# Two-layer transformer trunk with two attention branches, dense and expert FFN

A Trainium2 kernel in raw Bass, and a series of changes to it. Each change is traced through the code, then its result is given.

The kernel runs two mixer layers, the first followed by a dense feed-forward and the second by a routed expert feed-forward, over 256 tokens of width 1024. The sync engine streams weights into four ring slots, and the tensor engine multiplies and transposes into eight PSUM banks. The scalar and vector engines evacuate the banks into SBUF views of `mix`, `h` and `x`, and the pool engine computes the reciprocal norms. Two Python planners, `Banks` and `Slots`, number the fills and drains of the bank tiles and the loads and frees of the ring slots ahead of time. The engines then wait for those numbers on `filled`, `drained`, `loaded` and `freed`, with single-purpose semaphores such as `low_sq` and `exp_done` ordering the remaining steps.

## The inputs

The reference program's inputs, by name, type and shape:

~~~text
x: float32 [1, 256, 1024]
attn_norm: float32 [2, 1024]
w_in: float32 [2, 1024, 4256]
moba_q_norm: float32 [2, 64]
moba_k_norm: float32 [2, 64]
mla_cq_norm: float32 [2, 384]
w_uq: float32 [2, 384, 768]
mla_ckv_norm: float32 [2, 256]
w_ukv: float32 [2, 256, 1024]
mla_q_norm: float32 [2, 96]
mla_k_norm: float32 [2, 96]
w_branch_a: float32 [2, 512, 1024]
w_branch_b: float32 [2, 512, 1024]
w_out: float32 [2, 1024, 1024]
ffn_norm: float32 [2, 1024]
dense_w_gate_up: float32 [1, 1024, 5632]
dense_w_down: float32 [1, 2816, 1024]
router_w: float32 [1, 1024, 8]
expert_w_gate_up: float32 [1, 8, 1024, 5632]
expert_w_down: float32 [1, 8, 2816, 1024]
~~~

## The kernel

This version passes the check below. Parts that the changes do not touch are left out, as marked.

~~~python
import math
from contextlib import ExitStack
import numpy as np
import concourse.bass as bass
from concourse import mybir
F32 = mybir.dt.float32
I32 = mybir.dt.int32
ALU = mybir.AluOpType
ACT = mybir.ActivationFunctionType
AX_X = mybir.AxisListType.X
P = 128
D = 1024
T = 256
NT = T // P
DT = D // P
DEPTH = 2
EPS = 1e-6
NEG = -1e30
THETA = 500000.0
HEADS = 8
A_DIM, A_ROT = 64, 16
B_NOPE, B_ROT, B_V = 64, 32, 64
B_DIM = B_NOPE + B_ROT
WIDTH = HEADS * A_DIM
Q_RANK, KV_RANK = 384, 256
LOW = Q_RANK + KV_RANK + B_ROT
OFF_Q, OFF_K, OFF_V, OFF_LOW = 0, WIDTH, 2 * WIDTH, 3 * WIDTH
OFF_GATE = OFF_LOW + LOW
DFF = 2816
GROUP = 256
NGROUP = DFF // GROUP
NFT = DFF // P
NEXP, TOPK = 8, 2
CAP = 96
PASSES = -(-T // CAP)
ITEMS = NEXP * PASSES
SLOTS = 4
SLOT = 3 * GROUP * DT
CONST = {}
# ... lines 40 to 45 left out
NCONST = _at
def constants():
    c = np.zeros((P, NCONST), np.float32)
    def put(name, a):
        c[:, CONST[name][0]:CONST[name][1]] = a
# ... lines 51 to 67 left out
class Tile:
    def __init__(self, bank, fill, free, done):
        self.bank, self.fill, self.free, self.done = bank, fill, free, done
    def at(self, i, fills, drains):
        return Tile(self.bank, i * fills + self.fill, i * drains + self.free, i * drains + self.done)
class Banks:
    def __init__(self, n):
        self.fills, self.drains, self.turn = [0] * n, [0] * n, 0
    def use(self, bank, evacs=1):
        t = Tile(bank, self.fills[bank] + 1, self.drains[bank], self.drains[bank] + evacs)
        self.fills[bank] += 1
        self.drains[bank] += evacs
        return t
    def turns(self, n=8, evacs=1):
        self.turn = (self.turn + 1) % n
        return self.use(self.turn, evacs)
class Slots:
    def __init__(self, n):
        self.frees, self.loads = [0] * n, [0] * n
        self.last = [None] * n
    def use(self, slot, dmas, tile_key=None):
        before = self.last[slot]
        self.loads[slot] += 16 * dmas
        if tile_key is None:
            self.frees[slot] += 1
            self.last[slot] = self.frees[slot]
        else:
            self.last[slot] = tile_key
        return slot, before, self.loads[slot]
def trunk(nc, a, out):
    banks, slots = Banks(8), Slots(SLOTS)
    MIX = ["low", "q", "k", "v", "up", "g0", "g1", "g2", "g3", "bra", "brb", "wo0", "wo1"]
    MIX_DMAS = {"up": 2}
    MIX_LAST = {"low": ("ckv", 1), "q": ("q", 1), "k": ("k", 1), "v": ("v", 1), "up": ("ukv", 1, 1),
                "g0": ("gate", 1), "g1": ("gate", 3), "g2": ("gate", 5), "g3": ("gate", 7),
                "bra": ("br", DT - 1), "brb": ("br", DT - 1), "wo0": None, "wo1": ("wo", 1, 1)}
    chunk, tile = {}, {}
    def plan_norm(n):
        for dp in range(DT // 2):
            tile["hT", n, dp] = banks.turns(8, 2)
    def plan_mixer(l):
        for j, name in enumerate(MIX):
            chunk[l, name] = slots.use(
                j % SLOTS, MIX_DMAS.get(name, 1), MIX_LAST[name] and (MIX_LAST[name][0], l, *MIX_LAST[name][1:]))
        plan_norm(2 * l)
        for t in range(NT):
            tile["cq", l, t] = banks.turns()
            tile["ckv", l, t] = banks.turns()
        for name in "qkv":
            for t in range(NT):
                tile[name, l, t] = banks.turns()
        for j, evacs in enumerate((2, 1, 2)):
            tile["lowT", l, j] = banks.turns(8, evacs)
        for t in range(NT):
            for half in range(2):
                tile["uq", l, t, half] = banks.turns()
        for t in range(NT):
            for half in range(2):
                tile["ukv", l, t, half] = banks.turns(8, 2)
        for hp in range(4):
            tile["aT", l, hp] = banks.turns()
        banks.turn = 3
        tile["s", l, 0] = banks.turns(4)
        for k in range(16):
            if k + 1 < 16:
                tile["s", l, k + 1] = banks.turns(4)
            tile["pT", l, k] = banks.turns(4)
            if k % 2 == 0:
                tile["gate", l, k // 2] = banks.use(4 + k // 2 % 2)
            if k in (6, 7):
                for h in range(4 * (k - 6), 4 * (k - 6) + 4):
                    tile["bT", l, h] = banks.turns(4)
            if k % 4 == 0:
                tile["y", l, k // 4] = banks.use(6 + k // 4 % 2)
            if k == 10:
                for j in range(2):
                    tile["yT", l, 0, j] = banks.turns(4)
        for j in range(2):
            tile["yT", l, 1, j] = banks.turns(4)
        for m in range(DT):
            tile["br", l, m] = banks.turns(6)
        for t in range(NT):
            for half in range(2):
                tile["wo", l, t, half] = banks.turns(8)
        plan_norm(2 * l + 1)
    plan_mixer(0)
    DENSE_TURNS = NGROUP // 2
    DENSE_SLOTS = (1, 2)
    dense_chunk = {}
    DENSE_FREES = [slots.frees[s] for s in DENSE_SLOTS]
    for s in range(2):
        dense_chunk[s] = slots.use(DENSE_SLOTS[s], 3)
        for _ in range(DENSE_TURNS - 1):
            slots.use(DENSE_SLOTS[s], 3)
    dense_chunk[2] = slots.use(DENSE_SLOTS[0], 3, ("dense", 1, 1))
    dense_gu = {}
    for s in range(4):
        dense_gu[s] = banks.use(s)
        for _ in range(DENSE_TURNS - 1):
            banks.use(s)
    for s in range(2):
        dense_gu[4 + s] = banks.use(s)
    for t in range(NT):
        for half in range(2):
            tile["dense", t, half] = banks.use(4 + 2 * t + half)
    plan_mixer(1)
    tile["route"] = banks.use(0)
    tile["rank"] = banks.use(1, 1)
    EXP_SLOTS = [(1, 2, 3, 0)[j % 4] for j in range(NGROUP)]
    frees0 = list(slots.frees)
    exp_chunk = [slots.use(s, 3, None if j < NGROUP - 1 else "last") for j, s in enumerate(EXP_SLOTS)]
    EXP_USES = [EXP_SLOTS.count(s) for s in range(SLOTS)]
    EXP_FREES = [x - y for x, y in zip(slots.frees, frees0)]
    exp_tile = {}
    tile["gather0"] = [banks.use(2, 4), banks.use(3, 4)]
    base_fills, base_drains = list(banks.fills), list(banks.drains)
    for ft in range(NFT):
        exp_tile["gu", ft] = banks.use(ft % 2)
    exp_tile["yT", 0], exp_tile["yT", 1] = banks.use(4), banks.use(5)
    exp_tile["y", 0], exp_tile["y", 1] = banks.use(6), banks.use(7)
    exp_tile["selT",] = banks.use(3)
    SCATTER_BANKS = (6, 7, 2, 3)
    for j, b in enumerate(SCATTER_BANKS):
        exp_tile["scatter", j] = banks.use(b)
    exp_tile["gather", 0], exp_tile["gather", 1] = banks.use(2, 4), banks.use(3, 4)
    EXP_FILLS = [x - y for x, y in zip(banks.fills, base_fills)]
    EXP_DRAINS = [x - y for x, y in zip(banks.drains, base_drains)]
    def item_tile(i, *key):
        t = exp_tile[key]
        return t.at(i, EXP_FILLS[t.bank], EXP_DRAINS[t.bank])
    with ExitStack() as ctx:
        def sb(name, shape, dt=F32):
            return ctx.enter_context(nc.sbuf_tensor(name, shape, dt))
        def sem(name):
            return ctx.enter_context(nc.semaphore(name))
        ps = [ctx.enter_context(nc.psum_tensor(f"ps{b}", [P, 512], F32)) for b in range(8)]
# ... lines 204 to 213 left out
        half_neg = sb("half_neg", [P, 16])
        mix = sb("mix", [P, 20224])
        n_items = sb("n_items", [1, 1], I32)
        def con(name):
            return cst[:, CONST[name][0]:CONST[name][1]]
# ... lines 219 to 228 left out
        def part(n):
            top[0] += n
            return top[0] - n
        o_low = part(2 * NT * WIDTH + 2 * 3 * P)
        low = mix[:, o_low:o_low + NT * LOW].rearrange("p (t c) -> p t c", t=NT)
        lowT = mix[:, o_low + NT * LOW:o_low + NT * LOW + 5 * T].rearrange("p (r c) -> p r c", r=5)
        y = mix[:, o_low:o_low + 2 * NT * WIDTH].rearrange("p (b t c) -> p b t c", b=2, t=NT)
        o_gate = part(2 * DT * T)
        gate = mix[:, o_gate:o_gate + 2 * DT * T].rearrange("p (m c) -> p m c", m=2 * DT)
        sq = [mix[:, o_gate + w * NT * HEADS * B_DIM:o_gate + (w + 1) * NT * HEADS * B_DIM] for w in range(2)]
        o_qka = part(2 * NT * WIDTH)
        qk_a = mix[:, o_qka:o_qka + 2 * NT * WIDTH].rearrange("p (w t c) -> p w t c", w=2, t=NT)
        yT = mix[:, o_qka:o_qka + 8 * T].rearrange("p (m c) -> p m c", m=8)
        o_v = part(2 * NT * WIDTH)
        v = mix[:, o_v:o_v + 2 * NT * WIDTH].rearrange("p (b t c) -> p b t c", b=2, t=NT)
        o_qkb = part(2 * NT * HEADS * B_DIM)
        qk_b = mix[:, o_qkb:o_qkb + 2 * NT * HEADS * B_DIM].rearrange("p (w t c) -> p w t c", w=2, t=NT)
        o_ta = part(4 * 4 * P)
        qkT_a = mix[:, o_ta:o_ta + 4 * 4 * P].rearrange("p (g c) -> p g c", g=4)
        o_tb = part(HEADS * 4 * P)
        qkT_b = mix[:, o_tb:o_tb + HEADS * 4 * P].rearrange("p (g c) -> p g c", g=HEADS)
        merged = mix[:, o_tb:o_tb + DT * T].rearrange("p (m c) -> p m c", m=DT)
        prod = mix[:, o_tb + DT * T:o_tb + DT * T + 4 * T].rearrange("p (b c) -> p b c", b=2)
        hflat = h[:, :, :].rearrange("p t c -> p (t c)")
        sc = hflat[:, 0:768].rearrange("p (b c) -> p b c", b=2)
        pr = hflat[:, 768:1536].rearrange("p (b c) -> p b c", b=2)
        rot_tmp = hflat[:, 1536:2048]
        pT = mix[:, o_low + 2 * NT * WIDTH:o_low + 2 * NT * WIDTH + 2 * 3 * P].rearrange("p (b c) -> p b c", b=2)
        assert top[0] <= 20224, top[0]
        top[0] = 0
        o = part(2 * T)
        sg = mix[:, o:o + 2 * T].rearrange("p (b c) -> p b c", b=2)
        o = part(2 * T)
        hff = mix[:, o:o + 2 * T].rearrange("p (b c) -> p b c", b=2)
        o = part(NT * CAP)
        sel = mix[:, o:o + NT * CAP].rearrange("p (t c) -> p t c", t=NT)
        o = part(NT * CAP)
        selg = mix[:, o:o + NT * CAP].rearrange("p (t c) -> p t c", t=NT)
        o = part(DT * CAP)
        hsel = mix[:, o:o + DT * CAP].rearrange("p (m c) -> p m c", m=DT)
        o = part(DT * CAP)
        yTe = mix[:, o:o + DT * CAP].rearrange("p (m c) -> p m c", m=DT)
        o = part(D)
        ye = mix[0:CAP, o:o + D]
        o = part(T)
        selT = mix[0:CAP, o:o + T]
        o = part(4 * (ITEMS + 2))
        route = mix[:, o:o + 4 * (ITEMS + 2)].rearrange("p (q i) -> p q i", q=4)
        o = part(8)
        stage, stage_g = mix[:, o:o + 4], mix[:, o + 4:o + 8]
        o = part(16 * 8)
        r16 = [mix[:, o + 16 * j:o + 16 * j + 16].rearrange("p (t e) -> p t e", t=NT) for j in range(8)]
        o = part(2 * 128)
        r128 = [mix[:, o + 128 * j:o + 128 * j + 128].rearrange("p (t e j) -> p t e j", t=NT, e=NEXP) for j in range(2)]
        o = part(16)
        r2 = [mix[:, o + 2 * j:o + 2 * j + 2] for j in range(8)]
        loaded = [sem(f"slot{s}_loaded") for s in range(SLOTS)]
        freed = [sem(f"slot{s}_freed") for s in range(SLOTS)]
        filled = [sem(f"bank{b}_filled") for b in range(8)]
        drained = [sem(f"bank{b}_drained") for b in range(8)]
        x_in = sem("x_in")
        const_in = sem("const_in")
        gain_in = sem("gain_in")
        half_set = sem("half_set")
        gcol_set = sem("gcol_set")
        norm_sq = sem("norm_sq")
        norm_ms = sem("norm_ms")
        norm_rstd = sem("norm_rstd")
        h_scaled = sem("h_scaled")
        low_sq = sem("low_sq")
        low_ms = sem("low_ms")
        low_rstd = sem("low_rstd")
        low_scaled = sem("low_scaled")
        kr_placed = sem("kr_placed")
        kb_copied = sem("kb_copied")
        sq_ready = sem("sq_ready")
        sq_used = sem("sq_used")
        head_ms = sem("head_ms")
        head_rstd = sem("head_rstd")
        qk_normed = sem("qk_normed")
        max_ready = sem("max_ready")
        exp_done = sem("exp_done")
        pv_done = sem("pv_done")
        gate_copied = sem("gate_copied")
        gate_ready = sem("gate_ready")
# ... lines 314 to 326 left out
        def view(b, *shape):
            n = math.prod(shape)
            flat = ps[b][:, 0:n]
            return flat if len(shape) == 1 else flat.rearrange("p (a c) -> p a c", a=shape[0])
        def w_view(slot, kts, cols, at=0):
            return ring[slot][:, at:at + kts * cols].rearrange("p (k c) -> p k c", k=kts)
        GU = DT * GROUP
        def ffn_views(slot):
            return (w_view(slot, DT, GROUP), w_view(slot, DT, GROUP, GU), w_view(slot, GROUP // P, D, 2 * GU))
        G0 = {"attn": 0, "ffn": DT, "cq": 2 * DT, "ckv": 2 * DT + 3}
        GL = 2 * DT + 5
        def gain(l, name, j):
            c = l * GL + G0[name] + j
            return gcol[:, c:c + 1]
        GAIN_ROW_DMAS = 4 * DEPTH
        block = ctx.enter_context(nc.Block())
        @block.sync
        def _(sp):
            def rows(ap):
                return ap.rearrange("(k p) c -> p k c", p=P)
            def until_free(slot, before):
                if isinstance(before, int):
                    sp.wait_ge(freed[slot], before)
                elif before is not None:
                    sp.wait_ge(filled[tile[before].bank], tile[before].fill)
            def load_mixer(l, names):
                w_in = a["w_in"][l]
                for name in names:
                    slot, before, _ = chunk[l, name]
                    until_free(slot, before)
                    if name == "up":
                        n = 3 * HEADS * B_DIM
                        parts = [(w_view(slot, 3, HEADS * B_DIM), rows(a["w_uq"][l])),
                                 (w_view(slot, 2, D, n), rows(a["w_ukv"][l]))]
                    elif name[:2] == "br":
                        w = a["w_branch_a"] if name == "bra" else a["w_branch_b"]
                        parts = [(w_view(slot, 4, D), rows(w[l]))]
                    elif name[:2] == "wo":
                        j = int(name[2])
                        parts = [(w_view(slot, 4, D), rows(a["w_out"][l, j * WIDTH:(j + 1) * WIDTH, :]))]
                    else:
                        at, n = {"low": (OFF_LOW, LOW), "q": (OFF_Q, WIDTH), "k": (OFF_K, WIDTH),
                                 "v": (OFF_V, WIDTH)}.get(name) or (OFF_GATE + WIDTH * int(name[1]), WIDTH)
                        parts = [(w_view(slot, DT, n), rows(w_in[:, at:at + n]))]
                    for dst, src in parts:
                        sp.dma_start(dst, src).then_inc(loaded[slot], 16)
            def load_group(slot, gate_up, down, j):
                for dst, src in zip(ffn_views(slot), (gate_up[:, bass.ds(j, GROUP)], gate_up[:, bass.ds(j + DFF, GROUP)],
                                                      down[bass.ds(j, GROUP), :])):
                    sp.dma_start(dst, rows(src)).then_inc(loaded[slot], 16)
            sp.dma_start(x[:, :, :], a["x"][0].rearrange("(t p) c -> p t c", p=P)).then_inc(x_in, 16)
            load_mixer(0, MIX)
            gu, dn = a["dense_w_gate_up"][0], a["dense_w_down"][0]
            for s in range(2):
                slot, before, _ = dense_chunk[s]
                until_free(slot, before)
                load_group(slot, gu, dn, s * GROUP)
            with sp.Fori(1, DENSE_TURNS) as i:
                for s in range(2):
                    slot = dense_chunk[s][0]
                    sp.wait_ge(freed[slot], i + DENSE_FREES[s])
                    load_group(slot, gu, dn, (2 * i + s) * GROUP)
            slot, before, _ = dense_chunk[2]
            until_free(slot, before)
            load_group(slot, gu, dn, (NGROUP - 1) * GROUP)
            load_mixer(1, MIX)
            def load_experts(k):
                with sp.Fori(0 if k else 1, NEXP) as e:
                    load_expert(e, e + k * NEXP)
            def load_expert(e, item):
                gu, dn = a["expert_w_gate_up"][0, e], a["expert_w_down"][0, e]
                frees = [0] * SLOTS
                for j in range(NGROUP):
                    slot, before, _ = exp_chunk[j]
                    if isinstance(item, int) and j < SLOTS:
                        until_free(slot, before)
                    elif j < SLOTS and slot == EXP_SLOTS[-1]:
                        t_ = item_tile(item - 1, "yT", 1)
                        sp.wait_ge(filled[t_.bank], t_.fill)
                    else:
                        sp.wait_ge(freed[slot], item * EXP_FREES[slot] + (frees0[slot] + frees[slot]))
                    frees[slot] += 1
                    load_group(slot, gu, dn, j * GROUP)
            load_expert(0, 0)
            load_experts(0)
            sp.wait_ge(items_known, 1)
            n = sp.value_load(n_items[0:1, 0:1], min_val=NEXP, max_val=ITEMS)
            with sp.If(n > NEXP):
                for k in range(1, PASSES):
                    load_experts(k)
            last = item_tile(n, "scatter", len(SCATTER_BANKS) - 1)
            sp.wait_ge(drained[last.bank], last.done)
            sp.dma_start(out[0].rearrange("(t p) c -> p t c", p=P), x[:, :, :]).then_inc(out_done, 16)
            sp.wait_ge(out_done, 16)
        @block.tensor
        def _(pe):
            def fill(t):
                pe.wait_ge(drained[t.bank], t.free)
            def start(t):
                if t.free:
                    fill(t)
            def evacuated(t):
                pe.wait_ge(drained[t.bank], t.done)
            def arrived(c):
                pe.wait_ge(loaded[c[0]], c[2])
            def norm_transposes(n):
                pe.wait_ge(h_scaled, 2 * n + 2)
                for dp in range(DT // 2):
                    t_ = tile["hT", n, dp]
                    start(t_)
                    for j in range(2):
                        for t in range(NT):
                            last = pe.transpose(ps[t_.bank][:, (2 * j + t) * P:(2 * j + t + 1) * P],
                                                h[:, t, (2 * dp + j) * P:(2 * dp + j + 1) * P], ident)
                    last.then_inc(filled[t_.bank], 1)
            def hT_ready(n):
                for dp in range(DT // 2):
                    evacuated(tile["hT", n, dp])
            def by_tokens(t_, t, w, cols, src, k0=0, kn=DT, first=True, final=True):
                for k in range(kn):
                    last = pe.matmul(ps[t_.bank][:, cols[0]:cols[1]], src[:, k0 + k, t * P:(t + 1) * P], w[k],
                                     start=first and k == 0, stop=final and k == kn - 1)
                return last
            def mixer(l):
# ... lines 451 to 455 left out
                for t in range(NT):
                    for name, lo, hi in (("cq", 0, Q_RANK), ("ckv", Q_RANK, LOW)):
                        t_ = tile[name, l, t]
                        start(t_)
# ... lines 460 to 470 left out
                pe.wait_ge(low_scaled, 4 * (l + 1))
                for j, rs in enumerate(((0, 1), (2,), (3, 4))):
                    t_ = tile["lowT", l, j]
                    start(t_)
                    for n, r in enumerate(rs):
                        for t in range(NT):
                            last = pe.transpose(ps[t_.bank][:, (2 * n + t) * P:(2 * n + t + 1) * P],
# ... lines 478 to 502 left out
                def q_k(k):
                    if k < HEADS:
                        lo = (k % 2) * A_DIM
                        both = qkT_a[lo:lo + A_DIM, k // 2, :]
                    else:
                        both = qkT_b[0:B_DIM, k - HEADS, :]
                    return both[:, 0:T], both[:, T:2 * T]
                def scores(k):
                    evacuated(tile["aT", l, k // 2] if k < HEADS else tile["bT", l, k - HEADS])
                    t_ = tile["s", l, k]
                    start(t_)
                    q, key = q_k(k)
                    pe.matmul(ps[t_.bank][:, 0:P], q[:, 0:P], key[:, 0:P], start=True, stop=True)
                    pe.matmul(ps[t_.bank][:, P:3 * P], q[:, P:T], key, start=True, stop=True).then_inc(filled[t_.bank], 1)
                def turn_probs(k):
                    pe.wait_ge(exp_done, 16 * l + k + 1)
                    t_ = tile["pT", l, k]
                    start(t_)
                    for j in range(3):
                        last = pe.transpose(ps[t_.bank][:, j * P:(j + 1) * P], pr[:, k % 2, j * P:(j + 1) * P], ident)
                    last.then_inc(filled[t_.bank], 1)
# ... lines 524 to 628 left out
            def ffn_in(bank, wg, wu, s, src, n):
                for j, w in enumerate((wg, wu)):
                    for kt in range(DT):
                        last = pe.matmul(ps[bank][:, j * n:(j + 1) * n], w[:, kt, s * P:(s + 1) * P], src[:, kt, 0:n],
                                         start=kt == 0, stop=kt == DT - 1)
                return last
            def dense():
                def gate_up(t_, slot, s):
                    fill(t_)
                    wg, wu, _ = ffn_views(slot)
                    ffn_in(t_.bank, wg, wu, s, hT, T).then_inc(filled[t_.bank], 1)
# ... lines 640 to 651 left out
                def down_first(t_, slot):
                    evacuated(t_)
                    wd = ffn_views(slot)[2]
                    for t in range(NT):
                        for half in range(2):
                            o = tile["dense", t, half]
                            fill(o)
                            pe.matmul(ps[o.bank][:, :], hff[:, 0, t * P:(t + 1) * P],
                                      wd[:, 0, half * 512:(half + 1) * 512], start=True, stop=False,
                                      skip_group_check=True)
                def turn(i, first):
                    for q in range(4):
                        s_next = (q + 1) % 4
# ... lines 665 to 718 left out
            def turn_results(i):
# ... lines 720 to 732 left out
                last.then_inc(filled[t_.bank], 1)
            def scatter(i):
                for key in (("y", 0), ("y", 1), ("selT",)):
                    evacuated(item_tile(i, *key))
# ... lines 737 to 742 left out
            def expert(i):
                def gate_up(ft):
                    slot, _, full = exp_chunk[ft // 2]
                    if ft % 2 == 0:
                        pe.wait_ge(loaded[slot], i * (48 * EXP_USES[slot]) + full)
                    t_ = item_tile(i, "gu", ft)
                    fill(t_)
                    wg, wu, _ = ffn_views(slot)
                    ffn_in(t_.bank, wg, wu, ft % 2, hsel, CAP).then_inc(filled[t_.bank], 1)
# ... lines 752 to 769 left out
                down(0)
                scatter(i)
                for ft in range(2, NFT):
                    gate_up(ft)
                    down(ft - 1)
                gather(i + 2, [item_tile(i, "gather", g) for g in range(2)])
                down(NFT - 1)
                for g in range(2):
                    evacuated(item_tile(i, "gather", g))
            pe.wait_ge(const_in, 16)
            pe.wait_ge(gain_in, 16 * GAIN_ROW_DMAS)
# ... lines 781 to 796 left out
            turn_results(n)
            scatter(n)
        @block.scalar
        def _(act):
            def full(t_):
                act.wait_ge(filled[t_.bank], t_.fill)
# ... lines 803 to 807 left out
                    act.dma_start(gcol_rows[r:r + n, :], a[w][l].rearrange("(r c) -> r c", c=P)).then_inc(gain_in, 16)
                at = 0
                for w, n in (("moba_q_norm", A_DIM), ("moba_k_norm", A_DIM), ("mla_q_norm", B_DIM), ("mla_k_norm", B_DIM)):
                    act.dma_start(g_heads[:, l, at:at + n], a[w][l].partition_broadcast(P)).then_inc(route_in, 16)
                    at += n
            act.dma_start(router[:, :, :], a["router_w"][0].rearrange("(k p) e -> p k e", p=P)).then_inc(route_in, 16)
            def copy_out(dst, t_, src):
                act.copy(dst, src).then_inc(drained[t_.bank], 1)
            def norm(n, l, gain_name):
                for t in range(NT):
                    act.activation(h[:, t, :], x[:, t, :], ACT.Square, accum_out=ss_x[:, t:t + 1]).then_inc(norm_sq, 1)
                for dp in range(1, DT // 2, 2):
                    t_ = tile["hT", n, dp]
                    full(t_)
                    for j in range(2):
                        act.mul(hT[:, 2 * dp + j, :], view(t_.bank, 2, T)[:, j, :],
                                gain(l, gain_name, 2 * dp + j)).then_inc(drained[t_.bank], 1)
            def mixer(l):
                norm(2 * l, l, "attn")
                for t in range(NT):
                    for name, j, n, at in (("cq", 0, Q_RANK, 0), ("ckv", 1, KV_RANK, Q_RANK)):
                        t_ = tile[name, l, t]
                        full(t_)
                        c = 2 * t + j
                        act.activation(mix[:, o_gate + c * Q_RANK:o_gate + c * Q_RANK + n], ps[t_.bank][:, 0:n], ACT.Square,
                                       accum_out=ss_low[:, c:c + 1]).then_inc(low_sq, 1)
                        m = n if name == "cq" else LOW - Q_RANK
                        copy_out(low[:, t, at:at + m], t_, ps[t_.bank][:, 0:m])
                act.wait_ge(low_sq, 4 * (l + 1))
                for w, name in enumerate("qk"):
                    for t in range(NT):
                        t_ = tile[name, l, t]
                        full(t_)
                        last = act.activation(sq[w][:, t * WIDTH:(t + 1) * WIDTH], ps[t_.bank][:, :], ACT.Square)
                        if t == NT - 1:
                            last.then_inc(sq_ready, 1)
                        copy_out(qk_a[:, w, t, :], t_, ps[t_.bank][:, :])
                for t in range(NT):
                    t_ = tile["v", l, t]
                    full(t_)
                    copy_out(v[:, 0, t, :], t_, ps[t_.bank][:, :])
                for j, rs in enumerate(((0, 1), (2,), (3, 4))):
                    t_ = tile["lowT", l, j]
                    full(t_)
                    for n, r in enumerate(rs):
                        g = gain(l, "cq", r) if r < 3 else gain(l, "ckv", r - 3)
                        act.mul(lowT[:, r, :], ps[t_.bank][:, n * T:(n + 1) * T], g).then_inc(drained[t_.bank], 1)
                act.wait_ge(sq_used, 4 * l + 1)
                n = HEADS * B_DIM // 2
                for t in range(NT):
                    for half in range(2):
                        t_ = tile["uq", l, t, half]
                        full(t_)
                        at = (2 * t + half) * n
                        last = act.activation(sq[0][:, at:at + n], ps[t_.bank][:, 0:n], ACT.Square)
                        if t + half == 2:
                            last.then_inc(sq_ready, 1)
# ... lines 865 to 875 left out
                for t in range(NT):
                    for half in range(2):
                        t_ = tile["ukv", l, t, half]
                        act.wait_ge(drained[t_.bank], t_.done)
                act.wait_ge(sq_used, 4 * l + 2)
                for t in range(NT):
                    last = act.activation(sq[1][:, t * 2 * n:(t + 1) * 2 * n], qk_b[:, 1, t, :], ACT.Square)
                last.then_inc(sq_ready, 1)
                for hp in range(4):
# ... lines 885 to 887 left out
                def exponentials(k):
                    act.wait_ge(max_ready, 16 * l + k + 1)
                    b, hd = k // HEADS, k % HEADS
                    for t, (lo, hi) in enumerate(((0, P), (P, 3 * P))):
                        last = act.activation(pr[:, k % 2, lo:hi], sc[:, k % 2, lo:hi], ACT.Exp,
                                              bias=neg_max[:, k % 2, t:t + 1], accum_out=row_sum[:, b, t, hd:hd + 1])
                    last.then_inc(exp_done, 1)
                exponentials(0)
                for k in range(16):
                    t_ = tile["pT", l, k]
                    full(t_)
                    if k >= 2:
                        used_values(l, k - 2)
                    copy_out(pT[:, k % 2, :], t_, ps[t_.bank][:, 0:3 * P])
                    if k + 1 < 16:
                        exponentials(k + 1)
                    if k % 2:
                        g = k // 2
                        t_ = tile["gate", l, g]
                        full(t_)
                        if g == 0:
# ... lines 909 to 918 left out
                for g in range(8):
                    t_ = tile["gate", l, g]
                    act.wait_ge(drained[t_.bank], t_.done)
                both = gate.rearrange("p (b m) c -> p b (m c)", b=2)
                for j in range(4):
                    part_ = both[:, :, j * 2 * T:(j + 1) * 2 * T]
                    act.activation(part_, part_, ACT.Sigmoid).then_inc(gate_ready, 1)
                for t in range(NT):
                    for half in range(2):
                        t_ = tile["wo", l, t, half]
                        act.wait_ge(drained[t_.bank], t_.done)
                norm(2 * l + 1, l, "ffn")
            def used_values(l, k):
                if k % 4 == 3:
                    t_ = tile["y", l, k // 4]
                    act.wait_ge(filled[t_.bank], t_.fill)
                else:
                    act.wait_ge(pv_done, 12 * l + k - k // 4 + 1)
            def turned_y(l, b):
                for j in range(2):
                    t_ = tile["yT", l, b, j]
                    full(t_)
                    copy_out(yT[:, 4 * b + 2 * j:4 * b + 2 * j + 2, :], t_, view(t_.bank, 2, T))
            def silu(t_, ft, n):
                full(t_)
                act.activation(sg[:, ft % 2, 0:n], ps[t_.bank][:, 0:n], ACT.Silu).then_inc(silu_done, 1)
# ... lines 945 to 955 left out
            for t in range(NT):
                for half in range(2):
                    t_ = tile["dense", t, half]
                    act.wait_ge(drained[t_.bank], t_.done)
            mixer(1)
            act.wait_ge(route_ready, 1)
            act.activation(r16[4], r16[1], ACT.Exp).then_inc(route_exp, 1)
            def gathered(t_, g):
                full(t_)
                for j in range(4):
                    m = 4 * g + j
                    act.mul(hsel[:, m, :], ps[t_.bank][:, j * CAP:(j + 1) * CAP], gain(1, "ffn", m)).then_inc(
                        drained[t_.bank], 1)
            gathered(tile["gather0"][1], 1)
            def results(i):
                t_ = item_tile(i, "y", 1)
                full(t_)
                copy_out(ye[:, 512:], t_, ps[t_.bank][0:CAP, :])
                t_ = item_tile(i, "selT")
                full(t_)
                copy_out(selT, t_, ps[t_.bank][0:CAP, 0:T])
# ... lines 977 to 994 left out
        def _(dve):
            steps = [0]
            def step(ins):
                steps[0] += 1
                ins.then_inc(dve_step, 1)
                dve.wait_ge(dve_step, steps[0])
            def full(t_):
                dve.wait_ge(filled[t_.bank], t_.fill)
# ... lines 1003 to 1029 left out
                def scale():
                    dve.wait_ge(head_rstd, 4 * l + w + 1)
                    step(dve.tensor_tensor(heads, heads, rs, ALU.mult))
                def gains():
                    step(dve.tensor_tensor(heads, heads, g, ALU.mult))
                def cross():
                    dve.tensor_tensor(tmp[:, :, :, 0:half], x12[:, :, :, half:], sin[:, :, :, 0:half], ALU.mult)
                    step(dve.tensor_tensor(tmp[:, :, :, half:], x12[:, :, :, 0:half], sin[:, :, :, half:], ALU.mult))
                def straight():
                    step(dve.tensor_tensor(x12, x12, cos, ALU.mult))
                def total():
                    step(dve.tensor_tensor(x12, x12, tmp, ALU.add))
                    dve.sem_inc(qk_normed, 1)
                return [scale, gains, cross, straight, total]
            def mixer(l):
                norm(2 * l, l, "attn")
                dve.wait_ge(low_rstd, l + 1)
                for t in range(NT):
                    for j, (lo, hi) in enumerate(((0, Q_RANK), (Q_RANK, Q_RANK + KV_RANK))):
                        t_ = tile[("cq", "ckv")[j], l, t]
                        dve.wait_ge(drained[t_.bank], t_.done)
                        dve.tensor_scalar(low[:, t, lo:hi], low[:, t, lo:hi], rs_low[:, 2 * t + j:2 * t + j + 1], None,
                                          ALU.mult).then_inc(low_scaled, 1)
                def sum_squares(w):
                    dve.wait_ge(sq_ready, 4 * l + w + 1)
                    dim = B_DIM if w >= 2 else A_DIM
                    dve.reduce_sum(ss_h[:, w, :], sq[w % 2][:, 0:NT * HEADS * dim].rearrange("p (h c) -> p h c", c=dim),
                                   AX_X).then_inc(sq_used, 1)
                for w in range(2):
                    sum_squares(w)
                    for t in range(NT):
                        t_ = tile["qk"[w], l, t]
                        dve.wait_ge(drained[t_.bank], t_.done)
                    for piece in head_pieces(l, w):
                        piece()
                sum_squares(2)
                sum_squares(3)
                for t in range(NT):
                    for half in range(2):
                        t_ = tile["uq", l, t, half]
                        dve.wait_ge(drained[t_.bank], t_.done)
                def softmax_max(k):
                    t_ = tile["s", l, k]
# ... lines 1073 to 1078 left out
                    ins.then_inc(drained[t_.bank], 1)
                    dve.wait_ge(drained[t_.bank], t_.done)
                    dve.reduce_max(row_max[:, k % 2, 0:1], sc[:, k % 2, 0:P], AX_X)
                    step(dve.reduce_max(row_max[:, k % 2, 1:2], sc[:, k % 2, P:3 * P], AX_X))
# ... lines 1083 to 1101 left out
                for m in range(DT):
# ... lines 1103 to 1108 left out
                    ins.then_inc(drained[t_.bank], 1)
                    dve.wait_ge(drained[t_.bank], t_.done)
                    dve.tensor_tensor(merged[:, m, :], pair[:, 0, :], pair[:, 1, :], ALU.add).then_inc(merged_ready, 1)
                add_to_x("wo", l)
                norm(2 * l + 1, l, "ffn")
            def add_to_x(*key):
                for t in range(NT):
                    for half in range(2):
                        t_ = tile[(*key, t, half)]
                        full(t_)
                        xs = x[:, t, half * 512:(half + 1) * 512]
                        dve.tensor_tensor(xs, xs, ps[t_.bank][:, :], ALU.add).then_inc(drained[t_.bank], 1)
            def hidden(t_, n_silu, ft, n):
                dve.wait_ge(silu_done, n_silu)
                dve.tensor_tensor(hff[:, ft % 2, 0:n], sg[:, ft % 2, 0:n], ps[t_.bank][:, n:2 * n], ALU.mult).then_inc(
                    drained[t_.bank], 1)
# ... lines 1125 to 1146 left out
            dve.tensor_copy(lg, view(t_.bank, NT, NEXP)).then_inc(drained[t_.bank], 1)
            dve.wait_ge(drained[t_.bank], t_.done)
            other = lg.unsqueeze(2).broadcast_to([P, NT, NEXP, NEXP])
            own = lg.unsqueeze(3).broadcast_to([P, NT, NEXP, NEXP])
# ... lines 1151 to 1180 left out
            def one_hot(dst, staged_, column, n_staged, gates, signal):
                dve.tensor_copy(staged_, route[:, :, bass.ds(column, 1)].rearrange("p q i -> p (q i)")).then_inc(staged, 1)
                dve.wait_ge(staged, n_staged)
                for t in range(NT):
                    last = dve.tensor_scalar(dst[:, t, :], slot_no, staged_[:, t:t + 1],
                                             staged_[:, 2 + t:3 + t] if gates else None, ALU.is_equal,
                                             *([ALU.mult] if gates else []))
                last.then_inc(signal, 1)
            def gathered(t_, g):
                full(t_)
                for j in range(4):
                    m = 4 * g + j
                    dve.tensor_scalar(hsel[:, m, :], ps[t_.bank][:, j * CAP:(j + 1) * CAP], gain(1, "ffn", m), None,
                                      ALU.mult).then_inc(drained[t_.bank], 1)
            one_hot(sel, stage, 1, 1, False, sel_ready)
            gathered(tile["gather0"][0], 0)
            def results(i):
                one_hot(selg, stage_g, i, i * 2 + 2, True, selg_ready)
                t_ = item_tile(i, "y", 0)
                full(t_)
                dve.tensor_copy(ye[:, 0:512], ps[t_.bank][0:CAP, :]).then_inc(drained[t_.bank], 1)
            def add_scatter(i):
                for j in range(4):
                    t_ = item_tile(i, "scatter", j)
                    full(t_)
                    t, half = j // 2, j % 2
                    xs = x[:, t, half * 512:(half + 1) * 512]
                    dve.tensor_tensor(xs, xs, ps[t_.bank][:, :], ALU.add).then_inc(drained[t_.bank], 1)
            def expert(i):
                silus = i * NFT + (NFT + 1)
                def mult(ft):
                    hidden(item_tile(i, "gu", ft), silus + ft, ft, CAP)
# ... lines 1213 to 1233 left out
        def _(pool):
            pool.memset(half_neg[:, :], -0.5).then_inc(half_set, 1)
            pool.wait_ge(half_set, 1)
            def rstd(dst, src, parts, ms_sem, n, done):
                for lo, hi, width in parts:
                    last = pool.tensor_scalar(dst[:, lo:hi], src[:, lo:hi], 1.0 / width, EPS, ALU.mult, ALU.add)
                last.then_inc(ms_sem, 1)
                pool.wait_ge(ms_sem, n)
                w = parts[-1][1]
                pool.tensor_tensor(dst[:, 0:w], dst[:, 0:w], half_neg[:, 0:w], ALU.pow).then_inc(done, 1)
            def norm(n):
                pool.wait_ge(norm_sq, 2 * n + 2)
                rstd(rs_x, ss_x, [(0, 2, D)], norm_ms, n + 1, norm_rstd)
            for l in range(DEPTH):
# ... lines 1248 to 1251 left out
                for w in range(4):
                    if w == 2:
                        for t in range(NT):
                            t_ = tile["ckv", l, t]
                            pool.wait_ge(drained[t_.bank], t_.done)
                        for t in range(NT):
                            dst = qk_b[:, 1, t, :].rearrange("p (h c) -> p h c", c=B_DIM)[:, :, B_NOPE:]
# ... lines 1259 to 1265 left out
_INS = ["x", "attn_norm", "w_in", "moba_q_norm", "moba_k_norm", "mla_cq_norm", "w_uq", "mla_ckv_norm", "w_ukv",
        "mla_q_norm", "mla_k_norm", "w_branch_a", "w_branch_b", "w_out", "ffn_norm", "dense_w_gate_up",
        "dense_w_down", "router_w", "expert_w_gate_up", "expert_w_down"]
def build(nc, shapes):
    args = {n: nc.dram_tensor(f"in_{n}_dram", s, F32, kind="ExternalInput").ap() for n, s in shapes.items()}
    out = nc.dram_tensor("out_dram", (1, T, D), F32, kind="ExternalOutput").ap()
    trunk(nc, args, out)
def kernel(**inputs):
    import concourse.bacc as _bacc
    from concourse.bass_utils import run_bass_kernel_spmd as _run
    nc = _bacc.Bacc("TRN2", target_bir_lowering=False, num_devices=1)
    arrays = {n: np.ascontiguousarray(inputs[n]) for n in _INS}
    arrays["consts"] = constants()
    build(nc, {n: a.shape for n, a in arrays.items()})
    r = _run(nc, [{f"in_{n}_dram": a for n, a in arrays.items()}], core_ids=[0])
    return r.results[0]["out_dram"]
~~~

## The check

Each version is built for the chip and then run in the instruction-level simulator with its race detector on. The run must end, and the outputs must be finite and agree with the reference within bounds. A version can fail by a data race (a PSUM bank conflict among them), a semaphore race, a deadlock, NaN or inf, wrong values, a read of memory that it has not written, or a refusal by the build. The simulator fills memory that was never written with NaN and refuses most reads of bytes that still belong to an earlier tile.

## Change 1, to the kernel above

~~~diff
--- before.py
+++ after.py
@@ -286,6 +286,7 @@
         freed = [sem(f"slot{s}_freed") for s in range(SLOTS)]
         filled = [sem(f"bank{b}_filled") for b in range(8)]
         drained = [sem(f"bank{b}_drained") for b in range(8)]
+        load_begun = sem("load_begun")
         x_in = sem("x_in")
         const_in = sem("const_in")
         gain_in = sem("gain_in")
@@ -414,8 +415,9 @@
             with sp.If(n > NEXP):
                 for k in range(1, PASSES):
                     load_experts(k)
-            last = item_tile(n, "scatter", len(SCATTER_BANKS) - 1)
-            sp.wait_ge(drained[last.bank], last.done)
+            for j, b in enumerate(SCATTER_BANKS):
+                last = item_tile(n, "scatter", j)
+                sp.wait_ge(drained[b], last.done)
             sp.dma_start(out[0].rearrange("(t p) c -> p t c", p=P), x[:, :, :]).then_inc(out_done, 16)
             sp.wait_ge(out_done, 16)
         @block.tensor
~~~

The change allocates an extra semaphore, `load_begun`, and has the sync engine wait on the drains of all four scatter banks, not only the last, before it stores `x`. Two things are to be checked: whether `drained[b]` reaches `item_tile(n, "scatter", j).done` for every bank in `SCATTER_BANKS`, and whether `load_begun` can be allocated with no instruction using it.

`exp_tile["scatter", j] = banks.use(b)` places tile j on bank `b`. One item drains banks 6 and 7 twice each, bank 2 five times and bank 3 six times. With B a bank's entry in `base_drains`, the four `done` counts at n are B+2n+2, B+2n+2, B+5n+1 and B+6n+2 for banks 6, 7, 2 and 3. `scatter(n)` first runs `evacuated` for `y` 0, `y` 1 and `selT`, which puts banks 6, 7 and 3 one below their counts. The last unit on each bank comes from `add_scatter(n)`, whose loop increments for j = 0 to 3 with no condition. The kernel above already waits for its j = 3 increment on bank 3, and j = 0, 1 and 2 are issued ahead of it. Every new wait is met.

`sem("load_begun")` enters `nc.semaphore(name)` like the 49 other semaphores printed. The Trainium skill's overview page gives 256 per NeuronCore. Engines hold semaphores by object, and no wait mentions `load_begun`. Its count stays at zero and blocks nobody.

Verdict: it passes the check.

Result: the version passed the check.

## Change 2, to the kernel above

~~~diff
--- before.py
+++ after.py
@@ -126,17 +126,17 @@
                 tile["ukv", l, t, half] = banks.turns(8, 2)
         for hp in range(4):
             tile["aT", l, hp] = banks.turns()
-        banks.turn = 3
-        tile["s", l, 0] = banks.turns(4)
+        banks.turn = 5
+        tile["s", l, 0] = banks.turns(6)
         for k in range(16):
             if k + 1 < 16:
-                tile["s", l, k + 1] = banks.turns(4)
-            tile["pT", l, k] = banks.turns(4)
+                tile["s", l, k + 1] = banks.turns(6)
+            tile["pT", l, k] = banks.turns(6)
             if k % 2 == 0:
-                tile["gate", l, k // 2] = banks.use(4 + k // 2 % 2)
+                tile["gate", l, k // 2] = banks.turns(6)
             if k in (6, 7):
                 for h in range(4 * (k - 6), 4 * (k - 6) + 4):
-                    tile["bT", l, h] = banks.turns(4)
+                    tile["bT", l, h] = banks.turns(6)
             if k % 4 == 0:
                 tile["y", l, k // 4] = banks.use(6 + k // 4 % 2)
             if k == 10:
@@ -829,7 +829,7 @@
                         t_ = tile[name, l, t]
                         full(t_)
                         c = 2 * t + j
-                        act.activation(mix[:, o_gate + c * Q_RANK:o_gate + c * Q_RANK + n], ps[t_.bank][:, 0:n], ACT.Square,
+                        act.activation(sq[0][:, 0:n] if c % 2 == 0 else sq[1][:, 0:n], ps[t_.bank][:, 0:n], ACT.Square,
                                        accum_out=ss_low[:, c:c + 1]).then_inc(low_sq, 1)
                         m = n if name == "cq" else LOW - Q_RANK
                         copy_out(low[:, t, at:at + m], t_, ps[t_.bank][:, 0:m])
~~~

The change puts the `s`, `pT`, `gate` and `bT` tiles into one rotation of six PSUM banks and sends the low-rank squares to `sq[0]` and `sq[1]`. Two things are to be checked: whether every `pT` and `gate` fill waits only for drains that the scalar engine reaches without that fill, and whether `ACT.Square` writes sharing columns of `sq[0]` or `sq[1]` are ordered.

From `banks.turn = 5` the rotation gives gate 3 bank 0 at k = 6 and `pT` 7 bank 0 at k = 7. In layer 0 bank 0 drains four times before attention, then for s 0, s 3, `pT` 4 and gate 3, so `pT` 7 has `free` 8 and `fill` 8. `turn_probs(7)` waits for 8 drains; without gate 3 there are 7. The scalar engine takes gate 3 at k = 7, only after `full(t_)` on `pT` 7 has seen 8 fills. Each waits for the other, so this place deadlocks. Attention follows the low-rank stage, so the second place is met first.

There c = 0 and c = 2 both write `sq[0][:, 0:384]`, columns of `mix` from `o_gate` = 2816. The second write waits for bank 7, whose first use has `free` 0, so `start(t_)` skips its wait. The first write signals only `low_sq`, awaited after the loop in `act.wait_ge(low_sq, 4 * (l + 1))`. Nothing orders the overlapping writes, which is a race. No printed line reads the low-rank squares themselves: only the `ss_low` sums are kept, and the q squares overwrite these columns.

Verdict: it fails with a data race.

Result: the version failed with a data race.

~~~text
RaceCondition: Single-core race (core 0)
WRITE(mix) without proper synchronization with prior op WRITE(mix) which is Activation instruction #25, but this WRITE is only synchronized with Activation instructions through #24.
Prior Instruction I-4212 : ACT Activation wait:S[bank5_filled]>=1 out=[dt.float32@mix_set+2816:[[20224, 128], [1, 384]], dt.float32@small_set+4:[[212, 128], [1, 1]]] in=[dt.float32@ps5_set:[[512, 128], [1, 384]], 0, 1, 0] func=ActivationFunctionType.Square  update:S[low_sq]++1
Current Instruction I-4218 : ACT Activation wait:S[bank7_filled]>=1 out=[dt.float32@mix_set+2816:[[20224, 128], [1, 384]], dt.float32@small_set+6:[[212, 128], [1, 1]]] in=[dt.float32@ps7_set:[[512, 128], [1, 384]], 0, 1, 0] func=ActivationFunctionType.Square  update:S[low_sq]++1
~~~

## Change 3, to the kernel above

This one passes the check and is taken as given; later changes start from it.

~~~diff
--- before.py
+++ after.py
@@ -141,9 +141,9 @@
                 tile["y", l, k // 4] = banks.use(6 + k // 4 % 2)
             if k == 10:
                 for j in range(2):
-                    tile["yT", l, 0, j] = banks.turns(4)
+                    tile["yT", l, 0, j] = banks.turns(6)
         for j in range(2):
-            tile["yT", l, 1, j] = banks.turns(4)
+            tile["yT", l, 1, j] = banks.turns(6)
         for m in range(DT):
             tile["br", l, m] = banks.turns(6)
         for t in range(NT):
~~~

## Change 4, on top of change 3

~~~diff
--- before.py
+++ after.py
@@ -414,8 +414,9 @@
             with sp.If(n > NEXP):
                 for k in range(1, PASSES):
                     load_experts(k)
-            last = item_tile(n, "scatter", len(SCATTER_BANKS) - 1)
-            sp.wait_ge(drained[last.bank], last.done)
+            for j, b in enumerate(SCATTER_BANKS):
+                last = item_tile(n, "scatter", j)
+                sp.wait_ge(drained[b], last.done)
             sp.dma_start(out[0].rearrange("(t p) c -> p t c", p=P), x[:, :, :]).then_inc(out_done, 16)
             sp.wait_ge(out_done, 16)
         @block.tensor
@@ -829,7 +830,7 @@
                         t_ = tile[name, l, t]
                         full(t_)
                         c = 2 * t + j
-                        act.activation(mix[:, o_gate + c * Q_RANK:o_gate + c * Q_RANK + n], ps[t_.bank][:, 0:n], ACT.Square,
+                        act.activation(sq[0][:, 0:n] if c % 2 == 0 else sq[1][:, 0:n], ps[t_.bank][:, 0:n], ACT.Square,
                                        accum_out=ss_low[:, c:c + 1]).then_inc(low_sq, 1)
                         m = n if name == "cq" else LOW - Q_RANK
                         copy_out(low[:, t, at:at + m], t_, ps[t_.bank][:, 0:m])
~~~

The change makes the sync engine wait on all four scatter banks before storing `x`, and sends the low-rank squares to `sq[0]` and `sq[1]` instead of four separate pieces of `mix`. Two things are to be checked: whether `drained[b]` reaches `last.done` for each bank in `SCATTER_BANKS`, and whether the `ACT.Square` writes that share columns of `sq[0]` or `sq[1]` are ordered.

The four scatter tiles sit on banks 6, 7, 2 and 3, one drain each. With B the entry in `base_drains`, their `done` counts at n are B+2n+2, B+2n+2, B+5n+1 and B+6n+2. `scatter(n)` waits for `y` 0, `y` 1 and `selT` to be evacuated, and `add_scatter(n)` then increments the banks in the order 6, 7, 2, 3 with no condition. The version it starts from already waits for the last of these, on bank 3. The other three are issued before it, so all four waits are met.

In the low-rank loop c = 2t + j, so both `cq` tiles, c = 0 and c = 2, now write `sq[0][:, 0:384]`, starting at column 2816 of `mix`. Between the two writes the scalar engine waits only for `filled` on banks 6 and 7. Bank 7 is on its first numbered fill with `free` 0, so that fill awaits no drain. The first `ACT.Square` reports on `low_sq`, which the scalar engine awaits only after the loop. The overlapping writes are unordered: a data race. No printed line reads these squares.

Verdict: it fails with a data race.

Result: the version failed with a data race.

~~~text
RaceCondition: Single-core race (core 0)
WRITE(mix) without proper synchronization with prior op WRITE(mix) which is Activation instruction #25, but this WRITE is only synchronized with Activation instructions through #24.
Prior Instruction I-4233 : ACT Activation wait:S[bank5_filled]>=1 out=[dt.float32@mix_set+2816:[[20224, 128], [1, 384]], dt.float32@small_set+4:[[212, 128], [1, 1]]] in=[dt.float32@ps5_set:[[512, 128], [1, 384]], 0, 1, 0] func=ActivationFunctionType.Square  update:S[low_sq]++1
Current Instruction I-4239 : ACT Activation wait:S[bank7_filled]>=1 out=[dt.float32@mix_set+2816:[[20224, 128], [1, 384]], dt.float32@small_set+6:[[212, 128], [1, 1]]] in=[dt.float32@ps7_set:[[512, 128], [1, 384]], 0, 1, 0] func=ActivationFunctionType.Square  update:S[low_sq]++1
~~~
